# A change to a kernel

A Trainium2 kernel in Tile. Each change is traced through the code before it is run; then its result is given, and at the end why.

## The inputs

From the reference program:

~~~python
D_MODEL = 1024
BATCH = 1
SEQ = 2048
DEPTH = 1
MIX_WIDTH = D_MODEL
ATTN_WIDTH = MIX_WIDTH // 2
SGU_WIDTH = MIX_WIDTH - ATTN_WIDTH
HEAD_DIM = 64
N_Q_HEADS = ATTN_WIDTH // HEAD_DIM
N_KV_HEADS = 2
Q_PER_KV = N_Q_HEADS // N_KV_HEADS
KV_WIDTH = N_KV_HEADS * HEAD_DIM
WINDOW = 128
BLOCK = 128
ROPE_THETA = 500000.0
ROT_DIM = HEAD_DIM // 4
SGU_CHUNK = 128
N_SGU_GROUPS = 4
SGU_GROUP_DIM = SGU_WIDTH // N_SGU_GROUPS
D_FF = -(-8 * D_MODEL // (3 * 256)) * 256
IN_WIDTH = ATTN_WIDTH + 2 * KV_WIDTH + 2 * SGU_WIDTH
LN_EPS = 1e-5
ALPHA = (2.0 * DEPTH) ** 0.25
BETA = (8.0 * DEPTH) ** -0.25
kernel_name = "hybrid_swa_sink_gmlp_deepnorm_block"
_drawn_inputs = setup_inputs
def setup_inputs(seed: int = 0) -> dict:
    key = jax.random.key(seed)
    ks = jax.random.split(key, 24)
    f32 = jnp.float32
    L = DEPTH
    def nrm(k, shape, scale):
        return jax.random.normal(k, shape, f32) * scale
    x = jax.random.normal(ks[0], (BATCH, SEQ, D_MODEL), f32)
    positions = jnp.broadcast_to(jnp.arange(SEQ, dtype=jnp.int32)[None, :], (BATCH, SEQ))
    col_scale = jnp.concatenate([
        jnp.ones((ATTN_WIDTH + KV_WIDTH,), f32),
        jnp.full((KV_WIDTH,), BETA, f32),
        jnp.full((2 * SGU_WIDTH,), BETA, f32)])
    w_in = nrm(ks[1], (L, D_MODEL, IN_WIDTH), D_MODEL ** -0.5) * col_scale
    return {
        "x": x,
        "positions": positions,
        "ln_in_g": 1.0 + nrm(ks[2], (D_MODEL,), 0.02),
        "ln_in_b": nrm(ks[3], (D_MODEL,), 0.02),
        "w_in": w_in,
        "b_in": nrm(ks[4], (L, IN_WIDTH), 0.02),
        "attn_sinks": nrm(ks[5], (L, N_Q_HEADS), 0.5),
        "sgu_ln_g": 1.0 + nrm(ks[6], (L, SGU_WIDTH), 0.02),
        "sgu_ln_b": nrm(ks[7], (L, SGU_WIDTH), 0.02),
        "sgu_w": nrm(ks[8], (L, N_SGU_GROUPS, SGU_CHUNK, SGU_CHUNK), 0.5 * SGU_CHUNK ** -0.5),
        "sgu_b": 1.0 + nrm(ks[9], (L, N_SGU_GROUPS, SGU_CHUNK), 0.1),
        "w_out": nrm(ks[10], (L, MIX_WIDTH, D_MODEL), BETA * MIX_WIDTH ** -0.5),
        "b_out": nrm(ks[11], (L, D_MODEL), 0.02),
        "ln_mix_g": 1.0 + nrm(ks[12], (L, D_MODEL), 0.02),
        "ln_mix_b": nrm(ks[13], (L, D_MODEL), 0.02),
        "w_gate": nrm(ks[14], (L, D_MODEL, D_FF), BETA * D_MODEL ** -0.5),
        "w_up": nrm(ks[15], (L, D_MODEL, D_FF), BETA * D_MODEL ** -0.5),
        "w_down": nrm(ks[16], (L, D_FF, D_MODEL), BETA * D_FF ** -0.5),
        "ln_ffn_g": 1.0 + nrm(ks[17], (L, D_MODEL), 0.02),
        "ln_ffn_b": nrm(ks[18], (L, D_MODEL), 0.02),
    }
def setup_inputs(seed=0):
    import zlib
    import numpy as np
    out = dict(_drawn_inputs(seed))
    spreads = {}
    factors = {'ln_in_g': 2.76,
     'ln_in_b': 2.896,
     'b_in': 6.45,
     'attn_sinks': 64.0,
     'sgu_ln_g': 64.0,
     'sgu_ln_b': 64.0,
     'sgu_b': 4.612,
     'b_out': 11.341,
     'ln_mix_g': 7.935,
     'ln_mix_b': 7.599,
     'ln_ffn_g': 8.228,
     'ln_ffn_b': 8.338}
    for name, (base, spread) in spreads.items():
        noise = np.random.default_rng([zlib.crc32(name.encode()), seed]).standard_normal(out[name].shape)
        drawn = base * np.exp(spread * noise) if base else spread * noise
        out[name] = __import__('jax').numpy.asarray(drawn.astype(out[name].dtype))
    for name, factor in factors.items():
        out[name] = (out[name] * factor).astype(out[name].dtype)
    return out
~~~

## The kernel

This version passes the check below. Parts that the changes do not touch are left out, as marked.

~~~python
from contextlib import ExitStack
import concourse.bass as bass
import concourse.tile as tile
from concourse import mybir
from concourse.masks import make_identity
from concourse._compat import with_exitstack
F32 = mybir.dt.float32
F32R = mybir.dt.float32r
I32 = mybir.dt.int32
U32 = mybir.dt.uint32
AF = mybir.ActivationFunctionType
ALU = mybir.AluOpType
PSUM = bass.MemoryType.PSUM
MAN = {mybir.EngineType.Pool}
DRAM = bass.MemoryType.DRAM
P = 128
S = 2048
D = 1024
NT = S // P
KT = D // P
NQ = 8
NKV = 2
G = NQ // NKV
HD = 64
ROT = 16
HALF = ROT // 2
ATTN = 512
QKV = 768
SGW = 512
NH = SGW // P
DFF = 2816
NF = DFF // P
ALPHA = 2.0 ** 0.25
EPS = 1e-5
NEG = -1e30
SCALE = HD ** -0.5
HTOK = S // 2
HTT = HTOK // P
THETA = 500000.0
GROUPS = ((0, 6), (6, 8), (14, 8))
PI_SAFE = 3.1415925
HALF_PI = 1.5707963267948966
INV_2PI = 0.15915494309189535
MAGIC = 12582912.0
def f32b(ap):
    return ap.bitcast(F32)
def two_pi_parts():
    import math
    from fractions import Fraction
    rest = Fraction("6.283185307179586476925286766559005768394")
    parts = []
    for _ in range(3):
        m, e = math.frexp(float(rest))
        q = Fraction(math.floor(m * 2 ** 11)) * Fraction(2) ** (e - 11)
        parts.append(float(q))
        rest -= q
    return parts + [float(rest)]
@with_exitstack
def hybrid_block(ctx, tc, x, pos, ln_col, ln_in_g, ln_in_b, wqkv, wsu, wsv, b_qkv, b_su, b_sv, sinks,
                 sgu_g, sgu_b, wsT, bs, w_out, b_out, mix_col, mix_g, mix_b, w_gate, w_up, w_down,
                 ffn_g, ffn_b, out):
    nc = tc.nc
    V, A, PL, PE, SP = nc.vector, nc.scalar, nc.gpsimd, nc.tensor, nc.sync
    def pool(stack, name, bufs, **kw):
        return stack.enter_context(tc.tile_pool(name=name, bufs=bufs, reuse_waits="tile", **kw))
    dram = pool(ctx, "dram", 1, space=DRAM)
    mixd = [[dram.tile([P, NH, P], F32, name=f"mix_{i}_{j}") for j in range(2)] for i in range(NT)]
    hTd = [dram.tile([P, 2, KT, 2, P], F32, name=f"hTd_{i}") for i in range(NT // 2)]
    t2d = dram.tile([P, 4, 512], F32, name="t2d")
    hd = [dram.tile([P, D], F32, name=f"hd_{i}") for i in range(NT)]
    vd_ = [dram.tile([P, SGW], F32, name=f"vd_{i}") for i in range(NT)]
    zd = [dram.tile([P, D], F32, name=f"zd_{i}") for i in range(NT)]
    h2d = [dram.tile([P, D], F32, name=f"h2d_{i}") for i in range(NT)]
    h2T = [dram.tile([P, KT, 512], F32, name=f"h2T_{i}") for i in range(NT // 4)]
    aD = [[dram.tile([P, n, HTOK], F32, name=f"aD_{f}_{h}") for h in range(2)] for f, n in GROUPS]
    tD = {nm: dram.tile([P, 4, n, 512], F32, name=f"tD_{nm}")
          for nm, n in [("h0", 4)] + [(f"d{g}", GROUPS[g][1] // 2) for g in range(len(GROUPS))]}
    accd = [[dram.tile([P, D], F32, name=f"accd_{g}_{i}") for i in range(NT)]
# ... lines 79 to 81 left out
    small = pool(ctx, "small", 3)
    front = ExitStack()
    pst = ExitStack()
    bc = {q: pool(ctx, "bc_" + q, 1, side="right") for q in ("b22", "t3")}
    rawp = pool(front, "rawp", 4, side="right")
    bsvp = pool(front, "bsvp", 1, side="right")
    bsv = bsvp.tile([P, SGW], F32, name="bsv")
    wsp = bsvp.tile([P, NH, 2, P], F32R, name="wsp")
    ident = base.tile([P, P], F32, name="ident")
    make_identity(nc, ident)
    nhalf = base.tile([P, 1], F32, name="nhalf")
    V.memset(nhalf, -0.5)
    gcol = base.tile([P, NH], F32, name="gcol")
    bcol = base.tile([P, NH], F32, name="bcol")
    sucol = base.tile([P, NH], F32, name="sucol")
    mcol = base.tile([P, 2, KT], F32, name="mcol")
    lncol = base.tile([P, 2, KT], F32, name="lncol")
    xrs = base.tile([P, NT], F32, name="xrs")
    xnm = base.tile([P, NT], F32, name="xnm")
    def raw(name):
        return rawp.tile([P, D], F32, tag="raw", name=name)
    def bcast(row_ap, name, p=None, tag="cst"):
        t = (p or cst).tile([P, D], F32, tag=tag, name=name)
        SP.dma_start(t, row_ap.partition_broadcast(P))
        return t
    def moments(src, n=D, rs=None):
        c = n // 512
        st = small.tile([P, 2, 6], F32, tag="st", name="st")
        mv = small.tile([P, 2], F32, tag="mv", name="mv")
        ve = small.tile([P, 1], F32, tag="ve", name="ve")
        if rs is None:
            rs = small.tile([P, 1], F32, tag="rs", name="rs")
        for j in range(c):
            V.bn_stats(st[:, j, :], src[:, j * 512:(j + 1) * 512])
        V.bn_aggr(mv, st[:, :c, :])
        V.tensor_scalar(ve, mv[:, 1:2], EPS, None, ALU.add)
        PL.tensor_tensor(rs, ve, nhalf, ALU.pow)
        return mv[:, 0:1], rs
    def normalize(dst, src, n=D):
        mu, rs = moments(src, n)
        V.tensor_scalar(dst, src, mu, rs, ALU.subtract, ALU.mult)
    def x_moments(src, i):
        mu, rs = moments(src, rs=xrs[:, i:i + 1])
        V.tensor_scalar(xnm[:, i:i + 1], mu, rs, -1.0, ALU.mult, ALU.mult)
    def x_normalize(t, i, act=False):
        if act:
            A.activation(t, t, AF.Identity, bias=xnm[:, i:i + 1], scale=xrs[:, i:i + 1])
        else:
            PL.tensor_scalar(t, t, xrs[:, i:i + 1], xnm[:, i:i + 1], ALU.mult, ALU.add)
    def affine(dst, z, g, b, eng=None):
        (eng or PL).tensor_tensor(dst, z, g, ALU.mult)
        (eng or PL).tensor_tensor(dst, dst, b, ALU.add)
    def ln_fused(dst, src, g, b, parts, store):
        mu, rs = moments(src)
        w = D // parts
        for j in range(parts):
            cs = slice(j * w, (j + 1) * w)
            V.scalar_tensor_tensor(dst[:, cs], src[:, cs], mu, g[:, cs], ALU.subtract, ALU.mult)
            V.scalar_tensor_tensor(dst[:, cs], dst[:, cs], rs, b[:, cs], ALU.mult, ALU.add)
            store(cs)
    def split_w(dst_hi, dst_lo, src, hi_eng, lo_eng):
        if hi_eng is A:
            A.activation(dst_hi, src, AF.Copy)
        else:
            hi_eng.tensor_copy(dst_hi, src)
        lo_eng.tensor_tensor(dst_lo, src, f32b(dst_hi), ALU.subtract)
    ps2 = pool(pst, "ps2", 2, space=PSUM)
    ps1 = pool(pst, "ps1", 4, space=PSUM)
    a1 = ExitStack()
    a1w = ExitStack()
    wqp = pool(a1w, "wqp", 1, side="right")
    cst = pool(a1w, "cst", 2, side="right")
    c1 = pool(a1, "c1", 1)
    wk = pool(a1, "wk", 2)
    xt = {}
    def load_x(i):
        t = raw(f"x{i}")
        SP.dma_start(t, x[i * P:(i + 1) * P, :])
        xt[i] = t
    posi = c1.tile([P, NT], I32, name="posi")
    load_x(0)
    load_x(1)
    SP.dma_start(lncol, ln_col)
    SP.dma_start(posi, pos)
    hT = {}
    def x_pair(m):
        for e in range(2):
            hT[2 * m + e] = wk.tile([P, 2, KT, P], F32R, tag="hT", bufs=3, name=f"hT{2 * m + e}")
        for c in range(2):
            ps = ps2.tile([P, 4, 2, P], F32, tag="two", name=f"pst{m}_{c}")
            ks = slice(4 * c, 4 * c + 4)
            for k in range(4):
                for e in range(2):
                    PE.transpose(ps[:, k, e], xt[2 * m + e][:, (4 * c + k) * P:(4 * c + k + 1) * P],
                                 ident)
            for k in range(4):
                kk = 4 * c + k
                A.activation(ps[:, k], ps[:, k], AF.Identity, bias=lncol[:, 1, kk:kk + 1],
                             scale=lncol[:, 0, kk:kk + 1])
            for e in range(2):
                t = hT[2 * m + e]
                A.activation(t[:, 0, ks], ps[:, :, e], AF.Copy)
                V.tensor_tensor(t[:, 1, ks], ps[:, :, e], f32b(t[:, 0, ks]), ALU.subtract)
        for e in range(2):
            SP.dma_start(hTd[m][:, :, :, e, :], f32b(hT[2 * m + e]))
    def x_gain(i):
        t = xt.pop(i)
        PL.tensor_tensor(t, t, g_in, ALU.mult)
        PL.tensor_tensor(t, t, bo, ALU.add)
        SP.dma_start(hd[i], t)
    wq = [wqp.tile([P, 2, QKV], F32R, name=f"wq{k}") for k in range(KT)]
    rwq = {}
    def load_wq(k):
        tag, bufs = (("pT", 2), ("pT", 2), ("hl", 2), ("hl", 2), ("qs", 2), ("qs", 2),
                     ("qT", 1), ("hT", 3))[k]
        rwq[k] = wk.tile([P, QKV], F32, tag=tag, bufs=bufs, name=f"rq{k}")
        SP.dma_start(rwq[k], wqkv[:, k, :])
    def split_wq(k):
        split_w(wq[k][:, 0, :], wq[k][:, 1, :], rwq[k], A, V)
    for k in range(KT):
        load_wq(k)
    load_x(2)
    load_x(3)
    g_in = bcast(ln_in_g, "g_in")
    bo = bcast(ln_in_b, "bo")
    bot = bcast(b_out, "bot", wk, "pT")
    bqkv = c1.tile([P, QKV], F32, name="bqkv")
    SP.dma_start(bqkv, b_qkv.partition_broadcast(P))
    sink = c1.tile([P, NQ], F32, name="sink")
    SP.dma_start(sink, sinks.partition_broadcast(P))
    nsink = c1.tile([P, NQ], F32, name="nsink")
    SP.dma_start(bsv, b_sv.partition_broadcast(P))
    SP.dma_start(sucol, b_su)
    SP.dma_start(gcol, sgu_g)
    SP.dma_start(bcol, sgu_b)
    SP.dma_start(mcol, mix_col)
    cos2 = c1.tile([P, NT, 2, HALF], F32, name="cos2")
    sin2 = c1.tile([P, NT, 2, HALF], F32, name="sin2")
    def rotary():
        inv = c1.tile([P, HALF], F32, name="inv")
        for j in range(HALF):
            PL.memset(inv[:, j:j + 1], THETA ** (-2.0 * j / ROT))
        posf = c1.tile([P, NT], F32, name="posf")
        V.tensor_copy(posf, posi)
        ang = c1.tile([P, NT, HALF], F32, name="ang")
        V.tensor_tensor(ang, posf.unsqueeze(2).broadcast_to([P, NT, HALF]),
                        inv.unsqueeze(1).broadcast_to([P, NT, HALF]), ALU.mult)
        kk = c1.tile([P, NT, HALF], F32, name="kk")
        kh = c1.tile([P, NT, HALF], F32R, name="kh")
        kl = c1.tile([P, NT, HALF], F32, name="kl")
        parts = two_pi_parts()
        for r in range(2):
            V.tensor_scalar(kk, ang, INV_2PI, MAGIC, ALU.mult, ALU.add)
            V.tensor_scalar(kk, kk, -MAGIC, None, ALU.add)
            if r == 0:
                V.tensor_copy(kh, kk)
                V.tensor_tensor(kl, kk, f32b(kh), ALU.subtract)
            for j, c in enumerate(parts):
                if r == 0 and j < 3:
                    V.scalar_tensor_tensor(ang, f32b(kh), -c, ang, ALU.mult, ALU.add)
                    V.scalar_tensor_tensor(ang, kl, -c, ang, ALU.mult, ALU.add)
                else:
                    V.scalar_tensor_tensor(ang, kk, -c, ang, ALU.mult, ALU.add)
        V.tensor_scalar(ang, ang, PI_SAFE, -PI_SAFE, ALU.min, ALU.max)
        A.activation(sin2[:, :, 1, :], ang, AF.Sin)
        A.activation(kk, ang, AF.Abs)
        V.tensor_scalar(kk, kk, -1.0, HALF_PI, ALU.mult, ALU.add)
        A.activation(cos2[:, :, 0, :], kk, AF.Sin)
        V.tensor_copy(cos2[:, :, 1, :], cos2[:, :, 0, :])
        V.tensor_scalar(sin2[:, :, 0, :], sin2[:, :, 1, :], -1.0, None, ALU.mult)
    def qbias():
        V.scalar_tensor_tensor(bo, bot, 1.0 / ALPHA, bo, ALU.mult, ALU.add)
        V.tensor_scalar(nsink, sink, -1.0, None, ALU.mult)
    curm = c1.tile([P, P], F32, name="curm")
    PL.memset(curm, 1.0)
    PL.affine_select(curm, curm, pattern=[[-1, P]], compare_op=ALU.is_ge, fill=0.0,
                     base=0, channel_multiplier=1)
    curb = curm.bitcast(U32).unsqueeze(1).broadcast_to([P, G, P])
    kT = c1.tile([P, NKV, 2, 3, P], F32R, name="kT")
    vd, vf = {}, {}
    qTt = {}
    pproj = {}
    def inproj(i, c0, c1_, nm):
        ps = ps1.tile([P, 512], F32, tag="one", name=f"p{nm}{i}")
        t = hT[i]
        for k in range(KT):
            for n, (a, b) in enumerate(((0, 0), (0, 1), (1, 0))):
                PE.matmul(ps[:, :c1_ - c0], t[:, a, k, :], wq[k][:, b, c0:c1_],
                          start=(k == 0 and n == 0), stop=(k == KT - 1 and n == 2))
        pproj[i, nm] = ps
    qks = {}
    NR = NQ + 2 * NKV
    def kv_post(i):
        ps = pproj.pop((i, "kv"))
        t = wk.tile([P, NR * HD + P], F32, tag="qs", name=f"qkv{i}")
        kk = [v_.rearrange("p (g d) -> p g d", g=NKV).unsqueeze(2).broadcast_to([P, NKV, 2, HD])
              for v_ in (ps[:, :P], bqkv[:, ATTN:ATTN + P])]
        V.tensor_tensor(t[:, ATTN:NR * HD].rearrange("p (g e d) -> p g e d", g=NKV, e=2), *kk,
                        ALU.add)
        V.tensor_tensor(t[:, NR * HD:], ps[:, P:2 * P], bqkv[:, ATTN + P:], ALU.add)
        qks[i] = t
    def v_post(i):
        v = qks[i][:, NR * HD:]
        t = wk.tile([P, 2, NKV, 2, HD], F32R, tag="vd", bufs=3, name=f"vd{i}")
        src = [v]
        if i:
            dv = wk.tile([P, P], F32, tag="dv", bufs=1, name=f"dv{i}")
            V.tensor_tensor(dv, v, vf.pop(i - 1), ALU.subtract)
            src.append(dv)
        vf[i] = v
        for c, v_ in enumerate(src):
            v_ = v_.rearrange("p (g d) -> p g d", g=NKV)
            A.activation(t[:, c, :, 0], v_, AF.Copy)
            V.tensor_tensor(t[:, c, :, 1], v_, f32b(t[:, c, :, 0]), ALU.subtract)
        vd[i] = t
    def q_post(i):
        ps = pproj.pop((i, "q"))
        t = qks[i]
        V.tensor_tensor(t[:, :ATTN], ps, bqkv[:, :ATTN], ALU.add)
        rot = t[:, :NR * HD].rearrange("p (h d) -> p h d", d=HD)[:, :, :ROT]
        rot = rot.rearrange("p h (a b) -> p h a b", a=2)
        t1 = wk.tile([P, NR, 2, HALF], F32, tag="rt1q", bufs=1, name=f"rt1_{i}")
        t2 = wk.tile([P, NR, 2, HALF], F32, tag="rt2q", bufs=1, name=f"rt2_{i}")
        cb = cos2[:, i].unsqueeze(1).broadcast_to([P, NR, 2, HALF])
        sb = sin2[:, i].unsqueeze(1).broadcast_to([P, NR, 2, HALF])
        V.tensor_tensor(t1, rot, cb, ALU.mult)
        V.tensor_tensor(t2, rot[:, :, ::-1, :], sb, ALU.mult)
        V.tensor_tensor(rot, t1, t2, ALU.add)
    def k_transpose(i):
        pk = ps1.tile([P, 512], F32, tag="one", name=f"pk{i}")[:, :NKV * P]
        for g in range(NKV):
            c = (NQ + 2 * g) * HD
            PE.transpose(pk[:, g * P:(g + 1) * P], qks[i][:, c:c + P], ident)
        pk = pk.rearrange("p (g t) -> p g t", g=NKV)
        r = i % 3
        A.activation(kT[:, :, 0, r, :], pk, AF.Copy)
        V.tensor_tensor(kT[:, :, 1, r, :], pk, f32b(kT[:, :, 0, r, :]), ALU.subtract)
    def q_transpose(i):
        pq = ps1.tile([P, 512], F32, tag="one", name=f"pq{i}")
        for j in range(NQ // 2):
            PE.transpose(pq[:, j * P:(j + 1) * P], qks[i][:, j * P:(j + 1) * P], ident)
        qks.pop(i)
        qT = wk.tile([P, 2, NQ // 2, P], F32R, tag="qT", bufs=1, name=f"qT{i}")
        for e in range(2):
            own, other = slice(e * HD, (e + 1) * HD), slice((1 - e) * HD, (2 - e) * HD)
            hi = qT[own, e].rearrange("p h t -> p (h t)")
            A.activation(hi, pq[own], AF.Copy)
            V.tensor_tensor(qT[other, e].rearrange("p h t -> p (h t)"), pq[own], f32b(hi),
                            ALU.subtract)
        qTt[i] = qT
    pr = {}
    def scores(i):
        qT = qTt.pop(i)
        r = i % 3
        blocks = slice(r, r + 1) if i == 0 else (slice(0, 3, 2) if r == 0 else slice(r - 1, r + 1))
        cur = 1 if r or i == 0 else 0
        mx = wk.tile([P, NQ], F32, tag="mx", name=f"mx{i}")
        nm = wk.tile([P, NQ], F32, tag="nm", name=f"nm{i}")
        sm = wk.tile([P, NQ], F32, tag="sm", name=f"sm{i}")
        es = wk.tile([P, NQ], F32, tag="es", name=f"es{i}")
        pbs = []
        for g in range(NKV):
            ps = ps2.tile([P, G, 2, P], F32, tag="two", name=f"ps{i}_{g}")
            pb = wk.tile([P, G, P], F32, tag="pb", bufs=3, name=f"pb{i}_{g}")
            for j in range(G):
                for a in range(2):
                    PE.matmul(ps[:, j, 1:] if i == 0 else ps[:, j], qT[:, j % 2, (g * G + j) // 2, :],
                              kT[:, g, a, blocks], start=(a == 0), stop=(a == 1))
            if i == 0:
                PL.memset(pb, NEG)
            else:
                A.activation(pb, ps[:, :, 1 - cur], AF.Copy)
            V.copy_predicated(pb, curb, ps[:, :, cur])
            gs = slice(g * G, (g + 1) * G)
            V.tensor_reduce(mx[:, gs], pb, op=ALU.max, axis=mybir.AxisListType.X)
            pbs.append(pb)
        V.scalar_tensor_tensor(nm, mx, -SCALE, nsink, ALU.mult, ALU.min)
        V.tensor_tensor(es, sink, nm, ALU.add)
        for h in range(NQ):
            pb = pbs[h // G][:, h % G, :]
            A.activation(pb, pb, AF.Exp, bias=nm[:, h:h + 1], scale=SCALE,
                         accum_out=sm[:, h:h + 1])
        A.activation(es, es, AF.Exp)
        pr[i] = (pbs, sm, es)
    def softmax(i):
        pbs, sm, es = pr[i]
        V.tensor_tensor(sm, sm, es, ALU.add)
        V.reciprocal(sm, sm)
        for g, pb in enumerate(pbs):
            gs = slice(g * G, (g + 1) * G)
            PL.tensor_tensor(pb, pb, sm[:, gs].unsqueeze(2).broadcast_to([P, G, P]), ALU.mult)
    pT = {}
    def p_transpose(i):
        for g, pb in enumerate(pr.pop(i)[0]):
            ps = ps1.tile([P, G * P], F32, tag="one", name=f"pt{i}_{g}")
            for j in range(G):
                PE.transpose(ps[:, j * P:(j + 1) * P], pb[:, j, :], ident)
            hl = wk.tile([P, 2, G * P], F32R, tag="hl", name=f"hl{i}_{g}")
            A.activation(hl[:, 0], ps, AF.Copy)
            V.tensor_tensor(hl[:, 1], ps, f32b(hl[:, 0]), ALU.subtract)
            t = wk.tile([P, 2, G * P], F32R, tag="pT", name=f"pT{i}_{g}")
            PL.affine_select(t.rearrange("p a (j t) -> p (a j) t", j=G),
                             f32b(hl).rearrange("p a (j t) -> p (a j) t", j=G),
                             pattern=[[0, 2 * G], [1, P]], compare_op=ALU.is_ge, fill=0.0,
                             base=0, channel_multiplier=-1)
            pT[i, g] = (hl, t)
    ats = {}
    def pv(i, g):
        if g == 0:
            ats[i] = wk.tile([P, NH, P], F32, tag="at", name=f"at{i}")
        at = ats[i]
        t = pT.pop((i, g))
        po = ps1.tile([P, G * P], F32, tag="one", name=f"po{i}_{g}")
        ops = [(t[1], vd[0], 0)] if i == 0 else [(t[0], vd[i - 1], 0), (t[1], vd[i], 1)]
        n = 0
        for w, vt, c in ops:
# ... lines 398 to 401 left out
        lo = wk.tile([HD, G * P], F32, tag="plo", name=f"plo{i}_{g}")
        A.activation(lo, po[HD:P, :], AF.Copy)
        V.tensor_tensor(at[g * HD:(g + 1) * HD].rearrange("p k t -> p (k t)"), po[0:HD, :], lo,
                        ALU.add)
        if g == NKV - 1:
            SP.dma_start(mixd[i][0], ats.pop(i))
    wsvt = [bc[q].tile([P, 2, 4, SGW], F32R, tag="b", name=f"wsv_{q}") for q in ("b22", "t3")]
    wsv_t = [wsvt[k // 4][:, :, k % 4, :] for k in range(KT)]
    def load_wsv(j):
        r = wk.tile([P, 2, SGW], F32, tag="rq", bufs=1, name=f"rsv{j}")
        SP.dma_start(r, wsv[:, 2 * j:2 * j + 2, :])
        t = wsvt[j // 2][:, :, 2 * (j % 2):2 * (j % 2) + 2]
        split_w(t[:, 0], t[:, 1], r, A, PL if j % 2 else V)
    GT = 2
    NG = NT // GT
    hTg = {}
    sgp = []
    def load_hT(gi):
        t = sgp[gi > 0 and gi % 2 == 0].tile([P, 2, KT, GT * P], F32R, name=f"hTg{gi}", tag="hTg")
        PL.dma_start(t, hTd[gi].rearrange("p a k e t -> p a k (e t)"))
        for i in range(gi * GT, (gi + 1) * GT):
            if i > 3:
                zf[i] = sgp[1].tile([P, SGW], F32, tag="zf", bufs=4, name=f"zf{i}")
                SP.dma_start(zf[i], vd_[i])
        hTg[gi] = t
    def load_h0(e):
        hT[NT + e] = wk.tile([P, 2, KT, P], F32R, tag="hT", bufs=3, name=f"h0_{e}")
        PL.dma_start(hT[NT + e], hTd[e // 2][:, :, :, e % 2, :])
    zf = {}
    rsu = []
    def load_rsu():
        for j in range(4):
            t = (sgp[0].tile([P, 2, SGW], F32, tag="rsu", name=f"rsu{j}") if j % 2 else
                 wk.tile([P, 2, SGW], F32, tag="rq", bufs=1, name=f"rsu{j}"))
            rsu.append(t)
            SP.dma_start(t, wsu[:, 2 * j:2 * j + 2, :])
    rwst = []
    def load_ws():
        rws = raw("rws").rearrange("p (a h t) -> p a h t", a=2, h=NH)
        SP.dma_start(rws[:, 0], wsT)
        SP.dma_start(rws[:, 1], bs.partition_broadcast(P))
        PL.affine_select(rws[:, 0], rws[:, 0], pattern=[[0, NH], [1, P]], compare_op=ALU.is_ge,
                         fill=0.0, base=0, channel_multiplier=-1)
        split_w(wsp[:, :, 0], wsp[:, :, 1], rws[:, 0], V, V)
        rwst.append(rws)
    wsu_t = []
    def load_wsu():
        for k in range(KT):
            t = sgp[0].tile([P, 2, SGW], F32R, tag=f"wsu{k}", name=f"wsu{k}")
            split_w(t[:, 0, :], t[:, 1, :], rsu[k // 2][:, k % 2, :], A, V)
            wsu_t.append(t)
    zz = {}
    pvs = {}
    def sgu_v_mm(i):
        t = hT.pop(NT + i if i < 4 else i)
        pv_ = ps1.tile([P, SGW], F32, tag="one", name=f"psv{i}")
        for k in range(KT):
            for n, (a, b) in enumerate(((0, 0), (0, 1), (1, 0))):
                PE.matmul(pv_, t[:, a, k, :], wsv_t[k][:, b, :],
                          start=(k == 0 and n == 0), stop=(k == KT - 1 and n == 2))
        pvs[i] = pv_
    def sgu_v_post(i):
        gv = (sgp[1].tile([P, SGW], F32, tag="zf", bufs=4, name=f"gv{i}") if 1 < i < 4 else
              wk.tile([P, SGW], F32, tag="gv", name=f"gv{i}"))
        V.tensor_tensor(gv, pvs.pop(i), bsv, ALU.add)
        A.activation(gv, gv, AF.Gelu)
        normalize(gv, gv, SGW)
        if i < 4:
            z_split(i, gv)
        else:
            SP.dma_start(vd_[i], gv)
    def z_split(i, src):
        if i < 2:
            z = rawp.tile([P, 2, SGW], F32R, tag="raw", name=f"z{i}")
        else:
            z = sgp[1].tile([P, 2, SGW], F32R, tag="z", bufs=2, name=f"z{i}")
        split_w(z[:, 0, :], z[:, 1, :], src, A, V)
        zz[i] = z
    uu = {}
    def sgu_u(gi, hh):
        t = hTg[gi] if hh == 0 else hTg.pop(gi)
        if gi == 0 and hh == 0:
            uu[gi] = raw("u0").rearrange("p (h t) -> p h t", h=NH)
        elif hh == 0:
            uu[gi] = up.tile([P, NH, GT * P], F32, tag="u", name=f"u{gi}")
        u = uu[gi]
        pu = ps1.tile([P, 2, GT * P], F32, tag="one", name=f"pu{gi}_{hh}")
        for j in range(2):
            h = 2 * hh + j
            hs = slice(h * P, (h + 1) * P)
            for k in range(KT):
                for n, (a, b) in enumerate(((0, 0), (1, 0), (0, 1))):
                    PE.matmul(pu[:, j, :], wsu_t[k][:, a, hs], t[:, b, k, :],
                              start=(k == 0 and n == 0), stop=(k == KT - 1 and n == 2))
        for j in range(2):
            h = 2 * hh + j
            A.activation(u[:, h, :], pu[:, j, :], AF.Gelu, bias=sucol[:, h:h + 1])
    def sgu_mix(gi):
        sg = sgp[1].tile([P, NH, GT, P], F32, tag="sg", bufs=2, name=f"sg{gi}")
        zs_ = [zz.pop(gi * GT + e) for e in range(GT)]
        for hh in range(NH // 2):
            pm = ps2.tile([P, 2, GT, 2, P], F32, tag="two", name=f"pm{gi}_{hh}")
            for j in range(2):
                h = 2 * hh + j
                hs = slice(h * P, (h + 1) * P)
                for e in range(GT):
                    for a in range(2):
                        PE.matmul(pm[:, j, e].rearrange("p b t -> p (b t)"), zs_[e][:, a, hs],
                                  wsp[:, h].rearrange("p b t -> p (b t)"),
                                  start=(a == 0), stop=(a == 1))
            for b in range(2):
                for j in range(2):
                    h = 2 * hh + j
                    o = sg[:, h] if b else cc[:, h, :].unsqueeze(1).broadcast_to([P, GT, P])
                    V.scalar_tensor_tensor(sg[:, h], pm[:, j, :, b, :], gcol[:, h:h + 1], o,
                                           ALU.mult, ALU.add)
        return sg
    def sgu_gate(gi, sg):
        s2 = sg.rearrange("p h e t -> p h (e t)")
        V.tensor_tensor(s2, s2, uu[gi], ALU.mult)
        for e in range(GT):
            PL.dma_start(mixd[gi * GT + e][1], sg[:, :, e, :])
    KVC = (ATTN, QKV, "kv")
    QC = (0, ATTN, "q")
    a1m = ExitStack()
    a1m.enter_context(tc.manual_schedule(engines=MAN))
    x_moments(xt[0], 0)
    x_normalize(xt[0], 0, True)
    x_moments(xt[1], 1)
    x_normalize(xt[1], 1, True)
    x_pair(0)
    for k in range(4):
        split_wq(k)
    rotary()
    for k in range(4, KT):
        split_wq(k)
    qbias()
    x_gain(0)
    x_gain(1)
    load_x(4)
    load_x(5)
    inproj(0, *KVC)
    inproj(0, *QC)
    for i in (2, 3):
        x_moments(xt[i], i)
        x_normalize(xt[i], i, True)
    kv_post(0)
    v_post(0)
    q_post(0)
    inproj(1, *KVC)
    inproj(1, *QC)
    k_transpose(0)
    q_transpose(0)
    x_pair(1)
    kv_post(1)
    v_post(1)
    q_post(1)
    x_gain(2)
    x_gain(3)
    x_moments(xt[4], 4)
    x_normalize(xt[4], 4)
    for i in range(NT):
        if i + 3 == NT:
            load_h0(0)
        scores(i)
        if i + 2 < NT:
            inproj(i + 2, *KVC)
        if i + 1 < NT:
            k_transpose(i + 1)
            q_transpose(i + 1)
        if i + 2 < NT:
            kv_post(i + 2)
            inproj(i + 2, *QC)
            softmax(i)
            q_post(i + 2)
        if i % 2 and i + 3 < NT:
            x_pair((i + 3) // 2)
        if 3 < i + 2 < NT:
            sgu_v_mm(i + 2)
        if i + 3 == NT:
            load_h0(1)
            a1w.close()
            a2w = ExitStack()
            sgp.append(pool(a2w, "sgr", 1, side="right"))
        if i + 2 == NT:
            load_rsu()
# ... lines 588 to 600 left out
        if i + 5 < NT:
            x_moments(xt[i + 5], i + 5)
        p_transpose(i)
        if 0 < i < NT - 1:
            pv(i - 1, 0)
            pv(i - 1, 1)
        if i + 2 < NT:
            v_post(i + 2)
        if 3 < i + 2 < NT:
            sgu_v_post(i + 2)
        if i + 5 < NT:
            x_normalize(xt[i + 5], i + 5)
        if i % 2 and i + 3 < NT:
            x_gain(i + 3)
            x_gain(i + 4)
        if i < 2:
            load_wsv(2 * i)
            load_wsv(2 * i + 1)
        if i + 6 < NT:
            load_x(i + 6)
    load_h0(3)
    sgu_v_post(1)
    sgu_u(0, 1)
    sgu_v_mm(2)
    pv(NT - 1, 0)
    pv(NT - 1, 1)
    sgu_v_mm(3)
    a1.close()
    bc.update({q: pool(ctx, "bc_" + q, 1) for q in ("b11", "t1", "t2")})
    a2 = ExitStack()
    sgp.append(pool(a2, "sgl", 1))
    c2 = pool(a2, "c2", 1)
    up = pool(a2, "up", 2)
    cc = c2.tile([P, NH, P], F32, name="cc")
    def sgu_bias():
        rws = rwst[0]
        ones = c2.tile([P, P], F32, name="ones")
        V.memset(ones, 1.0)
        prs = ps1.tile([P, 512], F32, tag="one", name="prs")
        PE.matmul(prs, ones, rws[:, 0].rearrange("p h t -> p (h t)"), start=True, stop=True)
        for h in range(NH):
            V.scalar_tensor_tensor(cc[:, h, :], prs[:, h * P:(h + 1) * P], bcol[:, h:h + 1],
                                   rws[:, 1, h, :], ALU.mult, ALU.add)
    def wo_quarter(q, k0, n):
        kk, c = {"b11": (0, 0), "b12": (0, 1), "b21": (1, 0), "b22": (1, 1)}[q]
        r0 = (4 * kk + k0) * P
        return w_out[r0:r0 + n * P, c * 512:(c + 1) * 512].rearrange("(k p) c -> p k c", p=P)
    wo_t = {}
    def wo_early(k0):
# ... lines 650 to 653 left out
        for nm, d, a, b in (("b11", "b11", None, None), ("t1", "b11", "b12", "b11"),
                            ("t2", "b11", "b22", "b11"), ("t3", "b12", "b22", "b12"),
                            ("b22", "b22", None, None)):
            if a:
                V.tensor_tensor(r[d], r[a], r[b], ALU.subtract)
            if k0 == 0:
                wo_t[nm] = bc[nm].tile([P, 2, 4, 512], F32R, tag="b", name=f"{nm}t_o")
            t = wo_t[nm][:, :, k0:k0 + 2]
            split_w(t[:, 0], t[:, 1], r[d], A, V)
            if nm == "t2":
                SP.dma_start(t2d[:, k0:k0 + 2], r[d])
    for gi in range(NG):
        if gi + 1 < NG:
            load_hT(gi + 1)
        if gi == 0:
            a1m.close()
        for i in range(gi * GT, (gi + 1) * GT):
            if gi == 1:
                sgu_v_post(i)
            elif gi:
                z_split(i, zf.pop(i))
        if gi:
            sgu_u(gi, 0)
        else:
            sgu_bias()
        sg = sgu_mix(gi)
        if gi:
            sgu_u(gi, 1)
        sgu_gate(gi, sg)
        if gi in (2, 4):
            wo_early(gi - 2)
    a2.close()
    a2w.close()
    pst.close()
    front.close()
    wr = pool(ctx, "wr", 7, side="right")
    ot = pool(ctx, "ot", 4, side="right")
# ... lines 691 to 693 left out
    bc.update({q: pool(ctx, "bc_" + q, 1) for q in ("b21", "t4")})
    oo = ExitStack()
    trp = pool(oo, "trp", 2)
    CHAIN = (("a11", "X", True), ("s1", "Z", True), ("s2", "X", False), ("s4", "Z", False),
             ("s3", "X", False), ("a12", "Y", True), ("a22", "X", False))
    TQ = ("t1", "t3", "t2", "t4")
    BOF = {"a11": "b11", "s1": "t1", "s2": "t2", "a12": "b21", "s3": "t3", "s4": "b22",
           "a22": "t4"}
    def raw8(name):
        return rp.tile([P, 2 * D], F32, tag="raw8", name=name)
    def split2(t, src, sl=None):
        hi, lo = (t[:, 0], t[:, 1]) if sl is None else (t[:, 0, sl], t[:, 1, sl])
        A.activation(hi, src, AF.Copy)
        V.tensor_tensor(lo, src, f32b(hi), ALU.subtract)
    class Left:
        def __init__(self, name, blocks, nk):
            self.name, self.b, self.nk, self.t, self.f = name, blocks, nk, {}, {}
        def temp(self, nm):
            t = st.tile([P, 4, P], F32, tag="s", name=f"{nm}_{self.name}")
            self.f[nm] = t[:, :self.nk, :]
            return self.f[nm]
        def make(self, p):
# ... lines 716 to 728 left out
            elif p == "s3":
                s = self.temp("s3")
                V.tensor_tensor(s, a11, a21, ALU.subtract)
            else:
                s = self.f["s2"]
                V.tensor_tensor(s, a12, s, ALU.subtract)
            t = wr.tile([P, 2, 4, P], F32R, tag="w", name=f"w{p}_{self.name}")
            split2(t, s, slice(0, self.nk))
            self.t[p] = t
    class Right:
        def __init__(self, name, load, nk, pre=False):
            self.name, self.load, self.nk, self.t, self.r = name, load, nk, {}, {}
            self.pre = pre
        def get(self, q):
            if q not in self.r:
                t = raw8(f"{q}_{self.name}").rearrange("p (k t) -> p k t", k=4)[:, :self.nk, :]
                if q in TQ:
                    SP.dma_start(t, tD[self.name][:, TQ.index(q)])
                else:
                    self.load(q, t)
                self.r[q] = t
            return self.r[q]
        def fetch(self):
            for q in ("b11", "t1", "t2") if self.pre else ("b11", "b12", "b22"):
                self.get(q)
        def halves(self):
            return [slice(k, min(k + 2, self.nk)) for k in range(0, self.nk, 2)]
        def split(self, nm, src):
            t = bc[nm].tile([P, 2, 4, 512], F32R, tag="b", name=f"{nm}t_{self.name}")
            for ks in self.halves():
                A.activation(t[:, 0, ks], src[:, ks], AF.Copy)
                V.tensor_tensor(t[:, 1, ks], src[:, ks], f32b(t[:, 0, ks]), ALU.subtract)
            self.t[nm] = t
        def diff(self, dst, a, b):
            for ks in self.halves():
                V.tensor_tensor(dst[:, ks], a[:, ks], b[:, ks], ALU.subtract)
        def make(self, p):
# ... lines 766 to 768 left out
            if self.pre:
                self.split(q, self.get(q))
                order = [BOF[x_] for x_, _, _ in CHAIN]
                n = order.index(q) + 3
                if n < len(order):
                    self.get(order[n])
# ... lines 775 to 795 left out
            elif q == "b22":
                src = r["b22"]
            else:
                src = r["t2"]
                self.diff(src, self.get("b21"), src)
            self.split(q, src)
    def combine(nm, load, k):
        t = raw8(f"tc_{nm}_{k}").rearrange("p (q t) -> p q t", q=4)
        for n, q in enumerate(("b11", "b12", "b22", "b21")):
            load(q, t[:, n:n + 1], slice(k, k + 1))
        V.tensor_tensor(t[:, 0], t[:, 1], t[:, 0], ALU.subtract)
        V.tensor_tensor(t[:, 1], t[:, 2], t[:, 1], ALU.subtract)
        V.tensor_tensor(t[:, 2], t[:, 2], t[:, 0], ALU.subtract)
        V.tensor_tensor(t[:, 3], t[:, 3], t[:, 2], ALU.subtract)
        PL.dma_start(tD[nm][:, :, k, :], t)
    def unit(name, nk, left, right, hooks, after=None):
        bank = {}
        for n, (p, x_, first) in enumerate(CHAIN):
            if first:
                bank[x_] = psf.tile([P, 512], F32, tag="f", name=f"{x_}_{name}")
            lt, rt = left.t[p], right.t[BOF[p]]
            for k in range(nk):
                for m, (a, b) in enumerate(((0, 0), (0, 1), (1, 0))):
                    PE.matmul(bank[x_], lt[:, a, k, :], rt[:, b, k, :],
                              start=(first and k == 0 and m == 0),
                              stop=(k == nk - 1 and m == 2), skip_group_check=True)
            hooks[p](bank[x_])
            if after:
                after(p)
    def load_m(j):
        t = raw8(f"rm{j}").rearrange("p (e a c) -> p e a c", e=2, a=2)
        for e in range(2):
            for a in range(2):
                SP.dma_start(t[:, e, a], mixd[2 * j + e][a].rearrange("p k t -> p (k t)"))
        v = t.rearrange("p e a (k t) -> p e a k t", k=4)
        return Left(f"o{j}", (v[:, 0, 0], v[:, 0, 1], v[:, 1, 0], v[:, 1, 1]), 4)
    def o_right():
        r = Right("o", lambda q, t: SP.dma_start(t, wo_quarter(q, 0, 4)), 4)
        r.t.update(wo_t)
        r.get("b21")
        r.r["t2"] = raw8("t2_o").rearrange("p (k t) -> p k t", k=4)
        SP.dma_start(r.r["t2"], t2d)
        return r
    hacc, zs = {}, {}
    def load_h(j):
        hacc[j] = []
        for e in range(2):
            t = ot.tile([P, D], F32, tag="o", name=f"hb{j}_{e}")
            SP.dma_start(t, hd[2 * j + e])
            hacc[j].append(t)
    def add_block(ac, seen, first, e, c, ps):
        s = ac[e][:, c * 512:(c + 1) * 512]
        if first and (e, c) not in seen:
            V.scalar_tensor_tensor(s, s, ALPHA, ps, ALU.mult, ALU.add)
        else:
            V.tensor_tensor(s, ps, s, ALU.add)
        seen.add((e, c))
    def block_hooks(ac, first, done):
        seen = set()
        def add(e, c, ps):
            add_block(ac, seen, first, e, c, ps)
        def y(ps):
            add(0, 0, ps)
            done(0)
        def x4(ps):
            add(1, 0, ps)
            done(1)
# ... lines 863 to 865 left out
    def o_hooks(j):
        ac = hacc.pop(j)
        def done(e):
            i = 2 * j + e
            mu, rs = moments(ac[e])
            nmr = small.tile([P, 1], F32, tag="nmr", name=f"nmr{i}")
            V.tensor_scalar(nmr, mu, rs, -1.0, ALU.mult, ALU.mult)
            A.activation(ac[e], ac[e], AF.Identity, bias=nmr, scale=rs)
            PL.dma_start(zd[i], ac[e])
            zs[i] = ac[e]
        return block_hooks(ac, True, done)
    def z_transpose(i):
        z = zs.pop(i)
        for j in range(2):
            ps = psf.tile([P, 512], F32, tag="f", name=f"ph{i}_{j}")
            tr = trp.tile([P, 4, P], F32, tag="tr", name=f"tr{i}_{j}")
# ... lines 882 to 884 left out
            for k in range(4):
                kk = 4 * j + k
                A.activation(tr[:, k], ps[:, k * P:(k + 1) * P], AF.Identity,
                             bias=mcol[:, 1, kk:kk + 1], scale=mcol[:, 0, kk:kk + 1])
            PL.dma_start(h2T[i // 4][:, 4 * j:4 * j + 4, (i % 4) * P:(i % 4 + 1) * P], tr)
    def z_affine(i):
        t = ot.tile([P, D], F32, tag="o", name=f"za{i}")
        SP.dma_start(t, zd[i])
        affine(t, t, fg[0], fg[1])
        PL.dma_start(h2d[i], t)
    def load_w(h, f):
        t = raw8(f"rw{h}_{f}").rearrange("p (a c) -> p a c", a=2)
        SP.dma_start(t[:, 0], w_gate[f])
        SP.dma_start(t[:, 1], w_up[f])
        v = t.rearrange("p a (b k c) -> p a b k c", b=2, k=4)
        return Left(f"{h}_{f}", (v[:, 0, 0], v[:, 0, 1], v[:, 1, 0], v[:, 1, 1]), 4)
    def h_load(h):
        def load(q, t, ks=slice(0, 4)):
            c, kk = {"b11": (0, 0), "b12": (1, 0), "b21": (0, 1), "b22": (1, 1)}[q]
            SP.dma_start(t, h2T[2 * h + c][:, 4 * kk + ks.start:4 * kk + ks.stop, :])
        return load
    def h_right(h):
        return Right(f"h{h}", h_load(h), 4, h == 0)
    def gu_hooks(h, f):
        v = {}
        def keep(nm, ps):
            if nm != "x2":
                t = ot.tile([P, 2, 512], F32, tag="o", name=f"{nm}_{h}_{f}")
                v[nm] = t[:, 0]
                if nm == "x1":
                    v["x2"], v["o"] = t[:, 1], t
            A.activation(v[nm], ps, AF.Copy)
        def add(nm, ps):
            V.tensor_tensor(v[nm], ps, v[nm], ALU.add)
        def y(ps):
            add("x1", ps)
            A.activation(v["x1"], v["x1"], AF.Silu)
        def z2(ps):
            add("x2", ps)
            A.activation(v["x2"], v["x2"], AF.Silu)
        def x3(ps):
            add("z1", ps)
            V.tensor_tensor(v["x2"], v["z1"], v["x2"], ALU.mult)
        def x4(ps):
            V.tensor_tensor(v["x1"], ps, v["x1"], ALU.mult)
            g, e = fpos[f]
            PL.dma_start(aD[g][h][:, e, :], v["o"].rearrange("p a t -> p (a t)"))
        return {"a11": lambda ps: keep("x1", ps), "s1": lambda ps: keep("z1", ps),
                "s2": lambda ps: keep("x2", ps), "a12": y, "s3": x3, "s4": z2, "a22": x4}
    def load_a(g, j):
        nk = GROUPS[g][1] // 2
        t = raw8(f"ra{g}_{j}").rearrange("p (e t) -> p e t", e=8)[:, :2 * nk]
        SP.dma_start(t, aD[g][j // 4][:, :, (j % 4) * 256:(j % 4 + 1) * 256])
        return Left(f"d{g}_{j}", (t[:, :nk, :P], t[:, nk:, :P], t[:, :nk, P:], t[:, nk:, P:]), nk)
    def d_load(g):
        f0, n = GROUPS[g]
        nk = n // 2
        def load(q, t, ks=slice(0, nk)):
            kk, c = {"b11": (0, 0), "b12": (0, 1), "b21": (1, 0), "b22": (1, 1)}[q]
            SP.dma_start(t, w_down[f0 + kk * nk + ks.start:f0 + kk * nk + ks.stop, :,
                                   c * 512:(c + 1) * 512].rearrange("f p c -> p f c"))
        return load
    def d_right(g):
        return Right(f"d{g}", d_load(g), GROUPS[g][1] // 2, True)
    dacc = {}
    def load_acc(g, j):
        dacc[g, j] = []
        for e in range(2):
            t = ot.tile([P, D], F32, tag="o", name=f"da{g}_{j}_{e}")
            SP.dma_start(t, (h2d if g == 0 else accd[g - 1])[2 * j + e])
            dacc[g, j].append(t)
    def d_hooks(g, j):
        ac = dacc.pop((g, j))
        def done(e):
            i = 2 * j + e
            if g + 1 < len(GROUPS):
                PL.dma_start(accd[g][i], ac[e])
            else:
                last = i == NT - 1
                ln_fused(ac[e], ac[e], fg[0], fg[1], 2 if last else 1,
                         lambda cs: PL.dma_start(out[i * P:(i + 1) * P, cs], ac[e][:, cs]))
        return block_hooks(ac, g == 0, done)
# ... lines 967 to 969 left out
    def load_left(u):
        return {"o": lambda _, j: load_m(j), "g": load_w, "d": load_a}[u[0]](*u[1:])
    def load_right(u):
        return {"o": lambda _: o_right(), "g": h_right, "d": d_right}[u[0]](u[1])
    def load_out(u):
        if u[0] == "o":
            load_h(u[2])
        elif u[0] == "d":
            load_acc(*u[1:])
    ORDER = [p for p, _, _ in CHAIN]
# ... lines 980 to 999 left out
        def after(p):
            if not last:
                lefts[n + 1].make(p)
            if new:
                rights[n + 1].make(p)
            if u in forms and p in ("s2", "a12"):
                for nm, k in forms[u][p == "a12":][:1]:
                    combine(nm, h_load(0) if nm == "h0" else d_load(int(nm[1])), k)
            if 0 < n <= NT // 2 and p in ("s4", "a12"):
                z_transpose(2 * (n - 1) + (p == "a12"))
# ... lines 1010 to 1024 left out
def kernel(**inputs):
# ... lines 1026 to 1028 left out
    def arr(n):
        return np.asarray(inputs[n])
    def kp(w):
        return w.reshape(KT, P, -1).transpose(1, 0, 2)
# ... lines 1033 to 1067 left out
    for name, a in data.items():
        a = np.ascontiguousarray(a)
        arrays[f"in_{name}"] = a
        args.append(nc.dram_tensor(f"in_{name}", a.shape, mybir.dt.from_np(a.dtype),
                                   kind="ExternalInput").ap())
    args.append(nc.dram_tensor("out_0", (S, D), F32, kind="ExternalOutput").ap())
# ... lines 1074 to 1078 left out
~~~

## The check

Each version is built for the chip and then run in the instruction-level simulator with its race detector on. The run must end, and the outputs must be finite and agree with the reference within bounds. A version can fail by a data race, a semaphore race, a deadlock, NaN or inf, wrong values, a read of memory that it has not written, or a refusal by the build. The simulator fills memory that was never written with NaN and refuses most reads of bytes that still belong to an earlier tile. Tile gives a tile its slot at its first write; tiles of one tag take their slots in the order in which the code first writes them, while other ready work may be reordered; a deadlock over slots is found when the kernel is built.

## Change 1, to the kernel above

~~~diff
--- before.py
+++ after.py
@@ -101,7 +101,7 @@
     def raw(name):
         return rawp.tile([P, D], F32, tag="raw", name=name)
     def bcast(row_ap, name, p=None, tag="cst"):
-        t = (p or cst).tile([P, D], F32, tag=tag, name=name)
+        t = (p or cst).tile([P, D], F32, tag=tag, name=name, **({"bufs": 1} if tag == "rq" else {}))
         SP.dma_start(t, row_ap.partition_broadcast(P))
         return t
     def moments(src, n=D, rs=None):
@@ -120,14 +120,17 @@
     def normalize(dst, src, n=D):
         mu, rs = moments(src, n)
         V.tensor_scalar(dst, src, mu, rs, ALU.subtract, ALU.mult)
-    def x_moments(src, i):
-        mu, rs = moments(src, rs=xrs[:, i:i + 1])
-        V.tensor_scalar(xnm[:, i:i + 1], mu, rs, -1.0, ALU.mult, ALU.mult)
-    def x_normalize(t, i, act=False):
-        if act:
+    def x_stats(src, i):
+        return moments(src, rs=xrs[:, i:i + 1])[0]
+    def x_moments(src, i, mu=None):
+        if mu is None:
+            mu = x_stats(src, i)
+        V.tensor_scalar(xnm[:, i:i + 1], mu, xrs[:, i:i + 1], -1.0, ALU.mult, ALU.mult)
+    def x_normalize(t, i, eng=None):
+        if eng is A:
             A.activation(t, t, AF.Identity, bias=xnm[:, i:i + 1], scale=xrs[:, i:i + 1])
         else:
-            PL.tensor_scalar(t, t, xrs[:, i:i + 1], xnm[:, i:i + 1], ALU.mult, ALU.add)
+            (eng or PL).tensor_scalar(t, t, xrs[:, i:i + 1], xnm[:, i:i + 1], ALU.mult, ALU.add)
     def affine(dst, z, g, b, eng=None):
         (eng or PL).tensor_tensor(dst, z, g, ALU.mult)
         (eng or PL).tensor_tensor(dst, dst, b, ALU.add)
@@ -164,10 +167,12 @@
     SP.dma_start(lncol, ln_col)
     SP.dma_start(posi, pos)
     hT = {}
-    def x_pair(m):
+    def x_pair(m, between=None):
         for e in range(2):
             hT[2 * m + e] = wk.tile([P, 2, KT, P], F32R, tag="hT", bufs=3, name=f"hT{2 * m + e}")
         for c in range(2):
+            if between and c:
+                between()
             ps = ps2.tile([P, 4, 2, P], F32, tag="two", name=f"pst{m}_{c}")
             ks = slice(4 * c, 4 * c + 4)
             for k in range(4):
@@ -196,20 +201,20 @@
                      ("qT", 1), ("hT", 3))[k]
         rwq[k] = wk.tile([P, QKV], F32, tag=tag, bufs=bufs, name=f"rq{k}")
         SP.dma_start(rwq[k], wqkv[:, k, :])
-    def split_wq(k):
-        split_w(wq[k][:, 0, :], wq[k][:, 1, :], rwq[k], A, V)
+    def split_wq(k, eng=None):
+        split_w(wq[k][:, 0, :], wq[k][:, 1, :], rwq[k], eng or A, V)
     for k in range(KT):
         load_wq(k)
     load_x(2)
     load_x(3)
-    g_in = bcast(ln_in_g, "g_in")
-    bo = bcast(ln_in_b, "bo")
-    bot = bcast(b_out, "bot", wk, "pT")
     bqkv = c1.tile([P, QKV], F32, name="bqkv")
     SP.dma_start(bqkv, b_qkv.partition_broadcast(P))
     sink = c1.tile([P, NQ], F32, name="sink")
     SP.dma_start(sink, sinks.partition_broadcast(P))
     nsink = c1.tile([P, NQ], F32, name="nsink")
+    g_in = bcast(ln_in_g, "g_in")
+    bo = bcast(ln_in_b, "bo")
+    bot = bcast(b_out, "bot", wk, "rq")
     SP.dma_start(bsv, b_sv.partition_broadcast(P))
     SP.dma_start(sucol, b_su)
     SP.dma_start(gcol, sgu_g)
@@ -231,6 +236,8 @@
         kl = c1.tile([P, NT, HALF], F32, name="kl")
         parts = two_pi_parts()
         for r in range(2):
+            if r:
+                yield
             V.tensor_scalar(kk, ang, INV_2PI, MAGIC, ALU.mult, ALU.add)
             V.tensor_scalar(kk, kk, -MAGIC, None, ALU.add)
             if r == 0:
@@ -249,8 +256,9 @@
         A.activation(cos2[:, :, 0, :], kk, AF.Sin)
         V.tensor_copy(cos2[:, :, 1, :], cos2[:, :, 0, :])
         V.tensor_scalar(sin2[:, :, 0, :], sin2[:, :, 1, :], -1.0, None, ALU.mult)
+    def res_bias():
+        V.scalar_tensor_tensor(bo, bot, 1.0 / ALPHA, bo, ALU.mult, ALU.add)
     def qbias():
-        V.scalar_tensor_tensor(bo, bot, 1.0 / ALPHA, bo, ALU.mult, ALU.add)
         V.tensor_scalar(nsink, sink, -1.0, None, ALU.mult)
     curm = c1.tile([P, P], F32, name="curm")
     PL.memset(curm, 1.0)
@@ -407,11 +415,13 @@
             SP.dma_start(mixd[i][0], ats.pop(i))
     wsvt = [bc[q].tile([P, 2, 4, SGW], F32R, tag="b", name=f"wsv_{q}") for q in ("b22", "t3")]
     wsv_t = [wsvt[k // 4][:, :, k % 4, :] for k in range(KT)]
+    rsv = {}
     def load_wsv(j):
-        r = wk.tile([P, 2, SGW], F32, tag="rq", bufs=1, name=f"rsv{j}")
-        SP.dma_start(r, wsv[:, 2 * j:2 * j + 2, :])
+        rsv[j] = wk.tile([P, 2, SGW], F32, tag="pT" if j < 2 else "hl", name=f"rsv{j}")
+        SP.dma_start(rsv[j], wsv[:, 2 * j:2 * j + 2, :])
+    def split_wsv(j):
         t = wsvt[j // 2][:, :, 2 * (j % 2):2 * (j % 2) + 2]
-        split_w(t[:, 0], t[:, 1], r, A, PL if j % 2 else V)
+        split_w(t[:, 0], t[:, 1], rsv.pop(j), A, PL if j % 2 else V)
     GT = 2
     NG = NT // GT
     hTg = {}
@@ -497,7 +507,7 @@
             h = 2 * hh + j
             A.activation(u[:, h, :], pu[:, j, :], AF.Gelu, bias=sucol[:, h:h + 1])
     def sgu_mix(gi):
-        sg = sgp[1].tile([P, NH, GT, P], F32, tag="sg", bufs=2, name=f"sg{gi}")
+        sg = up.tile([P, NH, GT, P], F32, tag="sg", name=f"sg{gi}")
         zs_ = [zz.pop(gi * GT + e) for e in range(GT)]
         for hh in range(NH // 2):
             pm = ps2.tile([P, 2, GT, 2, P], F32, tag="two", name=f"pm{gi}_{hh}")
@@ -521,45 +531,65 @@
         V.tensor_tensor(s2, s2, uu[gi], ALU.mult)
         for e in range(GT):
             PL.dma_start(mixd[gi * GT + e][1], sg[:, :, e, :])
+    REST = (8, 10, 11, 12)
     KVC = (ATTN, QKV, "kv")
     QC = (0, ATTN, "q")
     a1m = ExitStack()
     a1m.enter_context(tc.manual_schedule(engines=MAN))
-    x_moments(xt[0], 0)
-    x_normalize(xt[0], 0, True)
-    x_moments(xt[1], 1)
-    x_normalize(xt[1], 1, True)
-    x_pair(0)
-    for k in range(4):
-        split_wq(k)
-    rotary()
-    for k in range(4, KT):
-        split_wq(k)
-    qbias()
-    x_gain(0)
-    x_gain(1)
+    a1s = ExitStack()
+    a1s.enter_context(tc.manual_schedule(engines={mybir.EngineType.Activation,
+                                                  mybir.EngineType.DVE}))
+    mu0 = x_stats(xt[0], 0)
+    mu1 = x_stats(xt[1], 1)
+    x_moments(None, 0, mu0)
+    x_normalize(xt[0], 0, A)
+    x_moments(None, 1, mu1)
+    x_normalize(xt[1], 1, V)
+    split_wq(0)
+    split_wq(1)
+    split_wq(2, PL)
+    split_wq(3, PL)
+    def more_wq():
+        split_wq(4, PL)
+        split_wq(5, PL)
+    x_pair(0, more_wq)
+    split_wq(6)
+    split_wq(7)
+    for j in range(4):
+        load_wsv(j)
     load_x(4)
     load_x(5)
     inproj(0, *KVC)
     inproj(0, *QC)
-    for i in (2, 3):
-        x_moments(xt[i], i)
-        x_normalize(xt[i], i, True)
+    mu2 = x_stats(xt[2], 2)
+    mu3 = x_stats(xt[3], 3)
+    x_moments(None, 2, mu2)
+    x_normalize(xt[2], 2, A)
+    x_moments(None, 3, mu3)
+    x_normalize(xt[3], 3, V)
+    inproj(1, *KVC)
+    inproj(1, *QC)
+    rt_ = rotary()
+    next(rt_)
+    def more_rot():
+        for _ in rt_:
+            pass
+    x_pair(1, more_rot)
+    qbias()
     kv_post(0)
     v_post(0)
     q_post(0)
-    inproj(1, *KVC)
-    inproj(1, *QC)
     k_transpose(0)
     q_transpose(0)
-    x_pair(1)
     kv_post(1)
     v_post(1)
     q_post(1)
-    x_gain(2)
-    x_gain(3)
+    a1s.close()
+    for i in range(4):
+        xt.pop(i)
     x_moments(xt[4], 4)
     x_normalize(xt[4], 4)
+    res_bias()
     for i in range(NT):
         if i + 3 == NT:
             load_h0(0)
@@ -608,14 +638,19 @@
             v_post(i + 2)
         if 3 < i + 2 < NT:
             sgu_v_post(i + 2)
+        if i < 2:
+            split_wsv(2 * i)
+            split_wsv(2 * i + 1)
         if i + 5 < NT:
             x_normalize(xt[i + 5], i + 5)
         if i % 2 and i + 3 < NT:
             x_gain(i + 3)
             x_gain(i + 4)
-        if i < 2:
-            load_wsv(2 * i)
-            load_wsv(2 * i + 1)
+        if i in REST:
+            e = REST.index(i)
+            load_x(e)
+            x_normalize(xt[e], e)
+            x_gain(e)
         if i + 6 < NT:
             load_x(i + 6)
     load_h0(3)
~~~

### Trace

1. The diff, hunk by hunk.
- `bcast`: `bufs` 1 when the tag is "rq".
- `x_moments` is divided into `x_stats` and a tail; `x_normalize` takes an engine.
- `x_pair` gains `between`, called before its second `c`.
- `split_wq` gains an engine for the high half. `g_in`, `bo` and `bot` load after `bqkv` and `sink`; `bot` moves from tag "pT" to tag "rq".
- `rotary` becomes a generator; `res_bias` is taken out of `qbias`.
- `load_wsv` now only loads, into tags "pT" (j = 0, 1) and "hl" (j = 2, 3); `split_wsv` does the split.
- `sg` moves from `sgp[1]` to `up`.
- The prologue is rewritten under a second `manual_schedule` for ACT and DVE. All four `load_wsv` calls move there, and `x_gain` of 0 to 3 goes.
- The loop gains `split_wsv` after `p_transpose`, and a `REST` block that reloads x0 to x3.

2. Statistics. `mu0` and `mu1` are views of two "mv" tiles out of `small`'s three slots, and both are read by `x_moments(None, ...)` before a third is drawn. `xrs[:, i:i + 1]` is written by the Pool `pow` inside `x_stats` before `x_moments` reads it. For tiles 2 and 3 the same count of two holds. No name is read before it is written.

3. Splits with `PL`. `split_wq(2, PL)` gives `PL.tensor_copy(wq[k][:, 0, :], rwq[k])`, SBUF to SBUF, which Pool may do; only PSUM is barred to it. The low half stays on V. In Pool's order these come after both `pow` instructions and after the `curm` memset and `affine_select`, whose inputs do not depend on them. `more_wq` runs between the two halves of `x_pair(0)`; its inputs are the loads rq4 and rq5, in tag "qs". That closes.

4. hT slots, three of them: rq7, hT0, hT1. `x_pair(1)` writes hT2 first, into rq7's slot; `split_wq(7)` is earlier on ACT and DVE. hT3 needs hT0 free: `inproj(0)` and the store to `hTd[0]`. `inproj(0)` needs all eight `wq` splits, all written earlier on A, V and PL. No cycle here.

5. PSUM. `ps1` has four slots of tag "one": kv0, q0, kv1, q1 fill them. pk0 needs `kv_post(0)` to free kv0; `kv_post(0)` is written before `k_transpose(0)` and needs no PSUM of its own. `x_pair(1)` uses `ps2` only, two slots. `q_post(0)` needs `cos2`, finished by `more_rot` inside `x_pair(1)`, earlier in DVE order. The order holds.

6. `rotary` as generator. `next(rt_)` runs round r = 0 to the `yield`; the `for` in `more_rot` runs r = 1 and the Sin part. `kk`, `kh` and `ang` persist as locals. Nothing is left unexecuted.

7. `REST`. At i = 8 raw holds x12 and x13; x10 and x11 were gained at i = 7. x0 and x14 take their two slots. At i = 9 x12 and x13 are gained, and x15 needs one free slot. At i = 10, 11 and 12 come x1, x2 and x3, while x14 and x15 leave at i = 11. Each count stays at or under four. `xnm` and `xrs` columns 0 to 3 are still intact. `g_in` and `bo` are in `cst`, inside `a1w`, which closes at i = 13; the last use is i = 12. `xt.pop(i)` before the loop leaves keys that `load_x(e)` sets again.

8. `bot` in "rq": [P, 1024] F32, 4 KiB, like rsu0 which follows in that slot. It is released by `res_bias`, before the loop. `sg` in `up`: two slots in either pool, opened beside each other in `a2` and closed together. Both close.

9. Now the tags "pT" and "hl". In "pT" the first writes in code order are rq0, rq1, rsv0, rsv1, then `pT0_0`, `pT0_1`. In "hl": rq2, rq3, rsv2, rsv3, then `hl0_0`, `hl0_1`. Both have two slots (`wk` has `bufs` 2). The rsv loads wait for `split_wq(0)` to `split_wq(3)`, which are earlier, so all four rsv tiles get slots in the prologue.

10. When are they released? rsv0 by `split_wsv(0)` on A and V; rsv1 by `split_wsv(1)`, on A and, through `PL if j % 2 else V`, on Pool. These two stand at i = 0, after `p_transpose(i)`, `pv` and `v_post`. rsv2 and rsv3 are released by `split_wsv(2)` and `split_wsv(3)` at i = 1, and the low half of rsv3 is on Pool as well.

11. Trip i = 0 by hand. `p_transpose(0)`, g = 0: `A.activation(hl[:, 0], ps, AF.Copy)` is the first write of `hl0_0`, which needs rsv2's slot. `split_wsv(2)` uses only A and V, and `a1s` is closed by then, so the scheduler may pull it forward. `PL.affine_select(t...)` is the first write of `pT0_0`; it needs rsv0's slot, which A and V can also free early. So g = 0 could get through.

12. g = 1: `hl0_1` needs rsv3's slot. Its release needs the Pool `tensor_tensor` of `split_wsv(3)` at i = 1. `pT0_1` needs rsv1's slot, whose release needs the Pool `tensor_tensor` of `split_wsv(1)`, later in the code than the `affine_select` that writes `pT0_1`.

13. Could Pool run those subtractions first? `a1m.enter_context(tc.manual_schedule(engines=MAN))` with `MAN = {mybir.EngineType.Pool}` is open until gi = 0, after the loop, so Pool keeps written order. The `affine_select` for `pT0_1` waits for rsv1's slot, and the instruction that frees it sits behind it on Pool. The `hl0_1` path closes a second cycle: the same `affine_select` reads `hl0_1`, which waits for rsv3, which waits for a Pool instruction one trip later.

14. Could another slot serve? rsv1 is the only tile left besides `pT0_0`. `pT0_0` is released by `pv(0, 0)`, written at i = 1, and reads `hl0_0` and `vd0` on PE. If `pT0_0` were freed first, `pT0_1` might take that slot. But `hl0_1` has only rsv3's slot or that of `hl0_0`. `hl0_0` is read by the affine select and, if the `pT` pair's first entry feeds the previous-block product, by `pv(1, 0)`: `ops` for i = 1 uses `t[0]` of its own pair, and for i = 0 uses only `t[1]`, so `hl0_0` ends with the affine select and `t0_0` with `pv(0, 0)`.

15. Correction to step 14: in `pT[i, g] = (hl, t)`, `t[0]` is `hl` and `t[1]` is the masked tile. At i = 0 `pv` uses `t[1]`, the masked tile. So early reuse of the g = 0 slots needs `pv(0, 0)` pulled ahead on PE out of trip 1, with its `ps1` slot `po0_0`, written after `pt0_1` in tag "one". `po0_0` comes after pt1_0 and pt1_1 too, because `p_transpose(1)` precedes `pv(0, 0)`. First writes in one tag follow code order, and pt1_1 needs pt0_1 drained into `hl0_1` or else a free slot among four. The pt1_0 transposes need the Pool `softmax(1)` multiply, which is behind the stuck `affine_select`. So that route is shut.

16. Lines 398 to 401 and 588 to 600 are left out, as are block_hooks, kernel, make, wo_early and z_transpose; none can move the printed `split_wsv` calls.

17. Forecast: rsv1 and rsv3 hold slots that the first trip's `pT0_1` and `hl0_1` need, and Pool frees them only behind the instruction that waits. It is independent of data and schedule, and should show as a deadlock over slots when the kernel is built. Nothing found elsewhere comes before it.

Verdict before the run: it deadlocks (chance of passing: 5 in 100).

### Result

The version deadlocked.

~~~text
DeadlockException: Deadlock detected!
Tile rsu2_3888 (needed by I-3889, InstDMACopy from kernel.py::447) is waiting for a slot of tag 'rq' of pool 'wk' (bufs=1); all of that tag's slots are held by rsu0_3884.
Tile x8_1257 (needed by I-1258, InstDMACopy from kernel.py::162) is waiting for a slot of tag 'raw' of pool 'rawp' (bufs=4); all of that tag's slots are held by x4_405, x5_407, x6_823, x7_1043.
Tile pT0_1_809 (needed by I-810, InstTensorScalarAffineSelect from kernel.py::391) is waiting for a slot of tag 'pT' of pool 'wk' (bufs=2); all of that tag's slots are held by pT0_0_799, rsv1_399.
Tile vd3_1025 (needed by I-1028, InstActivation from kernel.py::302) is waiting for a slot of tag 'vd' of pool 'wk' (bufs=3); all of that tag's slots are held by vd0_611, vd1_638, vd2_811.
Tile ps2_0_1049 (needed by I-1051, InstMatmult from kernel.py::356) is waiting for a slot of tag 'two' of pool 'ps2' (bufs=2); all of that tag's slots are held by pst2_0_946, pst2_1_963.
If the tiles on a line above must be live at the same time, raise bufs= for their tag or give some of them another tag.
  line 1109, in kernel: with tile.TileContext(nc, schedule_with_timeline_sim=True) as tc:
~~~

## Trying a fix

Step 13 found it. The message's `pT0_1_809`, at the `affine_select` I-810, lacks a "pT" slot held by `pT0_0_799` and `rsv1_399`. The first trip needs both "hl" slots too, so all four `split_wsv` calls must precede `p_transpose(0)` in Pool's order.

~~~diff
--- before.py
+++ after.py
@@ -591,4 +591,6 @@
     x_normalize(xt[4], 4)
     res_bias()
+    for j in range(4):
+        split_wsv(j)
     for i in range(NT):
         if i + 3 == NT:
@@ -639,7 +641,4 @@
         if 3 < i + 2 < NT:
             sgu_v_post(i + 2)
-        if i < 2:
-            split_wsv(2 * i)
-            split_wsv(2 * i + 1)
         if i + 5 < NT:
             x_normalize(xt[i + 5], i + 5)
~~~

Pool now reaches the subtractions for `rsv1` and `rsv3` before trip 0. They wait only for their loads and ACT's high halves, and the loads wait only for `split_wq(0)` to `split_wq(3)`. Both tags are then free for trip 0, and no tile is added. The message's other waits look like consequences. The remaining risk is a fault hidden later, chiefly the `REST` reloads beside left-out users of "raw"; the printed counts stay within four. Chance of passing: 87 in 100.

The patched version passed the check.

The run confirms that moving all four splits cures the fault for the check; the patched version was not run on a chip. "needs both "hl" slots" is false: `hl0_1` can follow `hl0_0` once the first `affine_select` has read it. So "all four" is too strong: by the code, `split_wsv(3)` is due only before trip 1's second `affine_select`, and `split_wsv(0)` and `split_wsv(2)` put no instruction on Pool. Given up is the splits' spread over two trips.

## Why change 1 failed

The deciding rule is Pool's written order with Tile's slot rule: a tile waiting for its slot must not be first written on Pool ahead of the Pool instruction that frees that slot. The order comes from `tc.manual_schedule(engines=MAN)`, open until after the loop. Before the change, `load_wsv` loaded and split through tag "rq", so no `wsv` staging tile sat in the tags that `p_transpose` writes.

On a chip. The build stops while the instructions are being ordered, so no program exists and nothing reaches a chip.

The trace in hindsight. The forecast was right, and steps 12 and 13 decide it through `pT0_1`, `rsv1` and Pool's written order.

The second cycle is false at trip 0. Step 12, "`hl0_1` needs rsv3's slot", and step 13, "closes a second cycle": `hl0_0` is last read by the `affine_select` that writes `pT0_0`, because `pv(0, 0)` uses only `t[1]`, so `hl0_1` can take that slot, as step 14 finds. Step 15, "early reuse of the g = 0 slots needs `pv(0, 0)`", holds for `pT0_0` only. Step 17 repeats the claim for `hl0_1`. Step 14 is also false where it has `pv(0, 0)` in "reads `hl0_0` and `vd0` on PE": at i = 0 the product reads `t[1]`, which is `pT0_0`, and `vd0`, as step 15 corrects. The message lists no waiting `hl` tile.

By the code, `rsv3` would bite one trip later. `hl1_0` stays until `pv(1, 0)`, whose `po1_0` follows the `p_transpose(2)` tiles in tag "one". Those need Pool's `softmax(2)` multiply, written after the `affine_select` that reads `hl1_1`, so `hl1_1` needs the slot of `rsv3`. In the failing version that is freed on Pool only after the `affine_select` that reads `hl1_1`. No run tested this alone; the patched version splits `rsv3` before the loop.

The result settles step 11's doubt (`pT0_0` did get a slot) and step 14's (it was not freed first).

To carry over. When a staging tile is moved into a tag that a later tile shares, and its release is on an engine kept in written order, check that the release is written before any instruction on that engine that first writes, or waits for, a tile needing the slot.
